# A change to a kernel

A Trainium2 kernel in raw Bass. Each change is traced through the code before it is run; then its result is given, and at the end why.

## The inputs

From the reference program:

~~~python
D_MODEL = 2048
BATCH = 1
SEQ = 256
DEPTH = 1
HEAD_DIM = 64
A_HEADS = 16
A_KV_HEADS = 4
A_WINDOW = 128
A_BLOCK = 128
B_HEADS = 8
B_BLOCK = 256
B_TOPK = 3
B_QCHUNK = 32
C_HEADS = 8
C_LATENT = 128
IDX_HEADS = 8
IDX_DIM = 32
C_TOPK_MAX = 256
C_QCHUNK = 128
REL_BUCKETS = 32
REL_MAX_DIST = 2048
N_ATTN_HEADS = A_HEADS + B_HEADS + C_HEADS
PEER_HEADS = 8
PEER_KEYS = 128
PEER_N = PEER_KEYS * PEER_KEYS
PEER_QDIM = 256
PEER_TOPK = 16
PEER_TCHUNK = 128
EPS = 1e-6
NEG = -1e30
IN_SPLITS = (A_HEADS * HEAD_DIM, A_KV_HEADS * HEAD_DIM, A_KV_HEADS * HEAD_DIM,
             B_HEADS * HEAD_DIM, B_HEADS * HEAD_DIM, B_HEADS * HEAD_DIM,
             C_HEADS * HEAD_DIM, C_LATENT, IDX_HEADS * IDX_DIM, IDX_DIM, IDX_HEADS,
             D_MODEL, D_MODEL, D_MODEL)
IN_COLS = sum(IN_SPLITS)
kernel_name = "hybrid_gated_swa_moba_dsa_peer"
_drawn_inputs = setup_inputs
def setup_inputs(seed: int = 0) -> dict:
    key = jax.random.key(seed)
    ks = jax.random.split(key, 18)
    def nrm(k, shape, scale):
        return jax.random.normal(k, shape, jnp.float32) * scale
    L = DEPTH
    return {
        "x": nrm(ks[0], (BATCH, SEQ, D_MODEL), 1.0),
        "rel_bias": nrm(ks[1], (REL_BUCKETS, N_ATTN_HEADS), 0.5),
        "g_mix": 1.0 + nrm(ks[2], (L, D_MODEL), 0.02),
        "w_in": nrm(ks[3], (L, D_MODEL, IN_COLS), D_MODEL ** -0.5),
        "a_sinks": nrm(ks[4], (L, A_HEADS), 0.5),
        "c_lat_gain": 1.0 + nrm(ks[5], (L, C_LATENT), 0.02),
        "c_w_uk": nrm(ks[6], (L, C_LATENT, C_HEADS, HEAD_DIM), C_LATENT ** -0.5),
        "c_w_uv": nrm(ks[7], (L, C_LATENT, C_HEADS, HEAD_DIM), C_LATENT ** -0.5),
        "w_br_a": nrm(ks[8], (L, A_HEADS * HEAD_DIM, D_MODEL), (A_HEADS * HEAD_DIM) ** -0.5),
        "w_br_b": nrm(ks[9], (L, B_HEADS * HEAD_DIM, D_MODEL), (B_HEADS * HEAD_DIM) ** -0.5),
        "w_br_c": nrm(ks[10], (L, C_HEADS * HEAD_DIM, D_MODEL), (C_HEADS * HEAD_DIM) ** -0.5),
        "w_out": nrm(ks[11], (L, D_MODEL, D_MODEL), D_MODEL ** -0.5),
        "g_ffn": 1.0 + nrm(ks[12], (L, D_MODEL), 0.02),
        "peer_w_q": nrm(ks[13], (L, D_MODEL, PEER_HEADS * PEER_QDIM), D_MODEL ** -0.5),
        "peer_sub_keys": nrm(ks[14], (L, PEER_HEADS, 2, PEER_KEYS, PEER_QDIM // 2), (PEER_QDIM // 2) ** -0.5),
        "peer_u": nrm(ks[15], (L, PEER_N, D_MODEL), D_MODEL ** -0.5),
        "peer_v": nrm(ks[16], (L, PEER_N, D_MODEL), 0.25),
        "g_final": 1.0 + nrm(ks[17], (D_MODEL,), 0.02),
    }
def setup_inputs(seed=0):
    import zlib
    import numpy as np
    out = dict(_drawn_inputs(seed))
    spreads = {}
    factors = {'a_sinks': 23.462, 'c_lat_gain': 5.347, 'g_ffn': 10.319, 'g_final': 7.969}
    for name, (base, spread) in spreads.items():
        noise = np.random.default_rng([zlib.crc32(name.encode()), seed]).standard_normal(out[name].shape)
        drawn = base * np.exp(spread * noise) if base else spread * noise
        out[name] = __import__('jax').numpy.asarray(drawn.astype(out[name].dtype))
    for name, factor in factors.items():
        out[name] = (out[name] * factor).astype(out[name].dtype)
    return out
~~~

## The kernel

This version passes the check below. Parts that the changes do not touch are left out, as marked.

~~~python
import math
from contextlib import ExitStack
import numpy as np
import concourse.bass as bass
from concourse import mybir
F32 = mybir.dt.float32
FR = mybir.dt.float32r
U32 = mybir.dt.uint32
ALU = mybir.AluOpType
ACT = mybir.ActivationFunctionType
AX = mybir.AxisListType
P = 128
T, D = 256, 2048
NT = T // P
NK = D // P
# ... lines 16 to 24 left out
SCALE = HD ** -0.5
IDX_SCALE = (IDX_DIM ** -0.5) * (IDX_HEADS ** -0.5)
TAKEN = -3.0e38
# ... lines 28 to 38 left out
GB = GA + D
GC = GB + D
NRAW, NHL = 4, 2
FIRST_COLS = [CL, IK, IQ, IQ + P, KA, KA + P, VA, VA + P] + [KB + P * j for j in range(4)] + [VB + P * j for j in range(4)]
N_FIRST = len(FIRST_COLS)
PAIRS = 16
TURNED = [0, 6, 7, 12, 13, 14, 15]
WIDE = 512
NWIDE = D // WIDE
# ... lines 48 to 54 left out
PICK_STEPS = 13
PICKS = PH * PTOP
GTOK = 4
# ... lines 58 to 106 left out
def pick_plan():
    plan, done = {}, PICK_STEPS
    for u in range(N_EARLY):
        open_at = [k for k in range(PTOP) if (3 <= k < 10 if u == 0 else not quiet(u, k) and not on_pe(u, k)) and (u != 7 or k < 11) and (u != 8 or k > 9)]
        count = STEPS_BY_UNIT.get(u, 26)
        for n, k in enumerate(open_at):
            upto = done + (n + 1) * count // len(open_at) - n * count // len(open_at)
            plan[u, k] = [divmod(m, PICK_STEPS) for m in range(done, upto)]
            done = upto
# ... lines 116 to 128 left out
def build(nc, x, rel_bias, g_mix, w_in, a_sinks, c_lat_gain, c_w_uk, c_w_uv, w_br_a, w_br_b, w_br_c,
# ... lines 130 to 135 left out
    def sem(name):
        return ctx.enter_context(nc.semaphore(name))
    act_hi = at("act_hi", 0, [P, NK, T], FR)
    act_lo = at("act_lo", 16, [P, NK, T], FR)
    w_hi = at("w_hi", 32, [P, NHL, NK, P], FR)
    w_lo = at("w_lo", 48, [P, NHL, NK, P], FR)
    raw = at("raw", 64, [P, NRAW, NK, P])
    raw_wide = raw[:, :, :, :].rearrange("p s (a b) c -> p s a (b c)", b=WIDE // P)
# ... lines 144 to 154 left out
    ident = at("ident", 204.5, [P, P])
    sinkb = at("sinkb", 205, [P, A_HEADS])
    stat = at("stat", 205.0625, [P, 7, 8])
# ... lines 158 to 160 left out
    xin = at("xin", 96, [P, NT, D])
    junk0 = at("junk0", 112, [P, D])
# ... lines 163 to 175 left out
    gains = at("gains", 139.5, [P, NK + 1])
# ... lines 177 to 183 left out
    x1 = at("x1", 96, [P, NT, D])
    subk = at("subk", 112, [P, 2 * PH, P])
    gffn = at("gffn", 120, [P, D])
# ... lines 187 to 189 left out
    u_ring = at("u_ring", 64, [P, RING_U, D])
    xg = at("xg", 128, [P, NT, D])
# ... lines 192 to 225 left out
    one_root = at("one_root", 205.25, [P, 1])
    part = at("part", 205.4375, [P, NT, NWIDE])
# ... lines 228 to 230 left out
    row_ring = [at(f"row_ring{i}", kib, [P, D]) for i, kib in enumerate(ROW_AT)]
    v_raw = [at(f"v_raw{i}", kib, [P, D]) for i, kib in enumerate(V_AT)]
    v_lo = [at(f"v_lo{i}", kib, [P, D], FR) for i, kib in enumerate(V_AT)]
    v_hi = [at(f"v_hi{i}", kib, [P, D], FR) for i, kib in enumerate(VH_AT)]
    c_hi = [at(f"c_hi{i}", kib, [P, NT, P], FR) for i, kib in enumerate((205.46875, 202.0625, 88, 89))]
    c_lo = [at(f"c_lo{i}", kib, [P, NT, P], FR) for i, kib in enumerate((206.46875, 204, 90, 91))]
    x1f = [at(f"x1f{t}", kib, [P, D]) for t, kib in enumerate((72, 8))]
    gfin = at("gfin", 16, [P, D])
    outst = [at(f"outst{t}", kib, [P, D]) for t, kib in enumerate((128, 168))]
    ps = ctx.enter_context(nc.psum_tensor("ps", [P, 8, 512], F32))
# ... lines 241 to 243 left out
    bias_dram = nc.dram_tensor("bias_by_distance", (32, 384), F32, kind="Internal")
    onehot_dram = nc.inline_tensor(bucket_onehots(), name="bucket_onehots").ap()
    bias_d = bias_dram.ap()
    x1_d = nc.dram_tensor("x1_kept", (P, NT, D), F32, kind="Internal").ap()
    bias_full = nc.dram_tensor("bias_by_query", (32, P, T), F32, kind="Internal").ap()
    x_in = [sem(f"x_in{t}") for t in range(NT)]
    const_in = sem("const_in")
    sink_in = sem("sink_in")
    uk_in = sem("uk_in")
    raw_in = [sem(f"raw_in{i}") for i in range(NRAW)]
    wq_in = {kib: sem(f"wq{kib}_in") for kib in sorted(set(WQ_AT))}
    ident_ok = sem("ident_ok")
    pads_ok = sem("pads_ok")
    relx_ok = sem("relx_ok")
    hi_done = sem("hi_done")
# ... lines 259 to 265 stand in the diff
    rt_ok = sem("rt_ok")
    xn_ok = sem("xn_ok")
    pre_pe = sem("pre_pe")
    pre_ev = sem("pre_ev")
    bias_out = sem("bias_out")
    bias_sk = sem("bias_sk")
    xt_pe = sem("xt_pe")
    xt_hi = sem("xt_hi")
    xt_lo = sem("xt_lo")
    cn_ok = sem("cn_ok")
    turn_pe = sem("turn_pe")
    turn_ev = sem("turn_ev")
    ct_pe = sem("ct_pe")
    ct_ev = sem("ct_ev")
    up_pe = sem("up_pe")
# ... lines 281 to 378 left out
    x_v = x[0].rearrange("(t p) d -> p t d", p=P)
    out_v = out[0].rearrange("(t p) d -> p t d", p=P)
    u_tab, v_tab = peer_u[0], peer_v[0]
    def span(start, size):
        return slice(start, start + size) if isinstance(start, int) else bass.ds(start, size)
# ... lines 384 to 395 left out
    def hi_slot(b):
        return b % NHL if b < PKEYS // 2 else b % RING
# ... lines 398 to 411 left out
                body(kind, i, i + first)
    def peeled(eng, count, body):
        body(0)
        with eng.Fori(1, count) as i:
            body(i)
    def landed(n0, j):
        if isinstance(n0, int):
            return W_INC * ((n0 + j) // NRAW + 1)
        return (W_INC // NRAW) * n0 + W_INC * (j // NRAW + 1)
    block = ctx.enter_context(nc.Block())
    @block.sync
    def _(sp):
        sp.dma_start(xin[:, 0, :], x_v[:, 0, :]).then_inc(x_in[0], 16)
        sp.dma_start(gain_rows[0:NK, :], g_mix[0].rearrange("(k p) -> k p", p=P)).then_inc(const_in, 16)
# ... lines 426 to 432 stand in the diff
        def body(kind, i, b):
            qcol = LOOPS[kind][2]
            cols = [2 * P * i + qcol, 2 * P * i + (qcol + P)]
            cols += [2 * P * b + (g + P * par) for par in range(2) for g in (GA, GB, GC)]
            for j, c in enumerate(cols):
                sp.wait_ge(lo_done, 8 * b + (N_FIRST + j - NRAW + 1))
                sp.dma_start(raw[:, j % NRAW], w_in_v[:, :, span(c, P)]).then_inc(raw_in[j % NRAW], W_INC)
        attention_bodies(sp, body)
        def branch(i):
            for j in range(NRAW):
                sp.wait_ge(lo_done, NRAW * i + (N_BR + j - NRAW + 1))
                for v, k0, k1 in br_v:
                    sp.dma_start(raw[:, j, k0:k1], v[:, :, span(P * NRAW * i + P * j, P)]).then_inc(raw_in[j], W_INC // 3)
        peeled(sp, NK // NRAW, branch)
        def project(i):
            for j in range(NRAW):
                sp.wait_ge(lo_done, NRAW * i + (N_OUT + j - NRAW + 1))
                sp.dma_start(raw_wide[:, j], w_out_v[:, NRAW * j:NRAW * (j + 1), span(WIDE * i, WIDE)]).then_inc(raw_in[j], W_INC)
        project(0)
        sp.wait_ge(m_mul, NK)
        sp.dma_start(x1[:, :, :], x_v).then_inc(x1_in, 16)
        sp.dma_start(gffn[:, :], g_ffn.to_broadcast([P, D])).then_inc(x1_in, 16)
        sp.dma_start(subk[:, :, :], peer_sub_keys[0].rearrange("h s k d -> k (h s) d")).then_inc(sk_in, 16)
        def load_wq(u):
            sp.dma_start(wq[WQ_AT[u]][:, :, :], w_q_v[:, :, 2 * P * u:2 * P * (u + 1)]).then_inc(wq_in[WQ_AT[u]], 16)
        for i in range(1, NWIDE):
            project(i)
            if i < NWIDE - 1:
                load_wq(i - 1)
        for u in range(2, 4):
            sp.wait_ge(lo_done, N_WQ - 4 + 2 * (u - 1))
            load_wq(u)
        sp.wait_ge(x1_ok, NT * NWIDE)
        sp.dma_start(x1_d, x1[:, :, :]).then_inc(x1_out, 16)
        for u in range(4, 6):
            load_wq(u)
        for u in range(6, PH):
            sp.wait_ge(blk_done, N_WQ + 2 * (u - 6) + 2)
            load_wq(u)
        v_blocks = v_tab.rearrange("(b p) d -> b p d", p=P)
        def load_v(n):
            sp.dma_start(v_raw[n % RING][:, :], v_blocks[n]).then_inc(v_in[n % RING], 16)
        sp.wait_ge(idx_ok, NU)
        sp.wait_ge(s2_ev, 2 * PH)
        load_v(0)
        sp.wait_ge(pk_pe, 2)
        load_v(2)
        sp.wait_ge(c_pe, ACT_GROUPS + 4)
        load_v(1)
        sp.wait_ge(c_pe, ACT_GROUPS + LATE_GROUPS)
        load_v(3)
        for n in range(RING, PKEYS):
            sp.wait_ge(acc_ok, n - RING + 1)
            load_v(n)
            if n == 2 * V_FEW + RING - 1:
                for t in range(NT):
                    sp.dma_start(x1f[t][:, :], x1_d[:, t, :]).then_inc(res_in[t], 16)
            if n == 3 * V_FEW + RING - 1:
                sp.dma_start(gfin[:, :], g_final.rearrange("(a d) -> a d", a=1).to_broadcast([P, D])).then_inc(fin_in, 16)
        for t in range(NT):
            for h in range(2):
                cols = slice(D // 2 * h, D // 2 * (h + 1))
                sp.wait_ge(o_ok, 2 * t + h + 1)
                sp.dma_start(out_v[:, t, cols], outst[t][:, cols]).then_inc(out_in, 16)
        sp.wait_ge(out_in, 16 * 2 * NT)
    @block.gpsimd
    def _(pool):
        nc.gpsimd.memset(ident[:, :], 0.0).then_inc(ident_ok, 1)
# ... lines 501 to 506 stand in the diff
            pool.wait_ge(b_in[g % 2], 16 * (g // 2 + 1))
            pool.wait_ge(s_read, g)
            m1 = dsa_mask[:, 0:T].unsqueeze(1).to_broadcast([P, 2, T])
            m0 = dsa_mask[:, T:3 * P].unsqueeze(1).to_broadcast([P, 2, P])
            nc.gpsimd.tensor_tensor(cbias[:, :, 0:T], bias_st[:, g % 2], m1, ALU.add).then_inc(cb_ok, 1)
            nc.gpsimd.tensor_tensor(cbias[:, :, T:3 * P], bias_st[:, g % 2, :, P:T], m0, ALU.add).then_inc(cb_ok, 1)
        pool.wait_ge(bias_out, 32)
        src = bass.AP(bias_d.tensor, P - 1, [[3 * P, 32], [-1, P], [1, T]])
        pool.dma_start(bias_full, src).then_inc(bias_sk, 16)
        pool.wait_ge(bias_sk, 16)
        for g in range(2):
            load_bias(g)
        pool.wait_ge(score_ok, 1)
        nc.gpsimd.affine_select(out=score[:, 0:T], in_=score[:, 0:T], compare_op=ALU.is_ge, fill=NEG, base=P,
# ... lines 521 to 540 left out
        pool.wait_ge(x1_ok, NT * NWIDE)
# ... lines 542 to 544 left out
        def products(n):
            pool.wait_ge(u_in[SLOT[n]], u_count(n))
            for c in range(NWIDE):
# ... lines 548 to 550 left out
                last = nc.gpsimd.tensor_tensor(cols, cols, xg[:, 1, WIDE * c:WIDE * c + WIDE], ALU.mult)
# ... lines 552 to 574 left out
                products(n - 1)
        pool.wait_ge(prod_ok, pool_dots(N_EARLY, 0))
        for n in range(2 * LATE_OPS):
            unit, k = N_EARLY + n // PTOP % N_LATE, n % PTOP
            if k == 0:
                pool.wait_ge(idx_ok, unit + 1)
            if n == 0:
                pool.wait_ge(idx_ok, NU)
            elif n == 1:
                pool.wait_ge(c_pe, ACT_GROUPS + N_PRE)
            elif n in (14, 15):
                pool.wait_ge(acc_ok, V_FEW)
            else:
                op_done(pool, n - 2 if n < 14 else n - RING)
# ... lines 589 to 594 stand in the diff
        def high(n0, j):
            wait(act, blk_done, n0 + (j - NHL + 1))
# ... lines 597 to 622 stand in the diff
            rows = ps[:, PT_BANK + r % 2, 0:T].rearrange("p (t c) -> p t c", t=NT)
            if n == 0:
                nc.scalar.activation(clat[:, :, :], rows, ACT.Copy).then_inc(turn_ev, 1)
                act.wait_ge(turn_ev, 1)
                for t in range(NT):
                    i = nc.scalar.activation(junk0[:, P * t:P * t + P], clat[:, t], ACT.Square, accum_out=stat[:, 2, t:t + 1])
                i.then_inc(ssq_ok, 1)
                root(2, 2)
            else:
                c = P * (n - 6) if n < 8 else V_B + P * (n - 12)
                nc.scalar.activation(vals[:, :, c:c + P], rows, ACT.Copy).then_inc(turn_ev, 1)
        for n in range(N_FIRST):
            act.wait_ge(blk_done, n + 1)
            if n + 2 <= N_FIRST:
                high(0, n + 2)
# ... lines 638 to 661 left out
            if n == 3:
                act.wait_ge(ct_pe, 1)
                nc.scalar.activation(cT[:, :], ps[:, T_BANK, 0:T], ACT.Copy, scale=gains[:, NK:NK + 1]).then_inc(ct_ev, 1)
# ... lines 665 to 675 left out
            if 5 <= n < 11:
# ... lines 677 to 679 left out
                nc.scalar.activation(relu_st[:, unit % 2], ps[:, S_BANK + unit % 2, :], ACT.Relu, scale=IDX_SCALE).then_inc(lg_ev, 1)
        turned(N_FIRST - 1)
        def body(kind, i, b):
            n0 = 8 * b + N_FIRST
            def gate(j):
                act.wait_ge(blk_done, n0 + (j + 1))
                nc.scalar.activation(gates[:, span(6 * T * b + T * (j - 2), T)], ps[:, J + j % 2, 0:T], ACT.Tanh,
                                     scale=0.5).then_inc(evac_done, 1)
            def queries(par):
                act.wait_ge(blk_done, n0 + (par + 1))
# ... lines 690 to 692 left out
            def exps(par):
                act.wait_ge(nm_ok, 2 * b + (par + 1))
                for hh in range(2):
                    for t in range(NT):
                        cols = slice(T, 3 * P) if t == 0 else slice(0, T)
                        ins = nc.scalar.activation(probs[:, par, hh, cols], probs[:, par, hh, cols], ACT.Exp,
                                                   bias=smax[:, par, 1, t, hh:hh + 1], accum_out=rsum[:, par, t, hh:hh + 1])
# ... lines 700 to 710 left out
            def hi(j):
                high(n0, j)
# ... lines 713 to 737 left out
        for c in range(4):
            nc.scalar.activation(act_hi[:, 4 * c:4 * c + 4], yT[:, 4 * T * c:4 * T * (c + 1)].rearrange("p (k t) -> p k t", t=T),
                                 ACT.Copy).then_inc(y_hi, 1)
        high(N_BR, 1)
        def merge(i):
            for j in range(NRAW):
                m = NRAW * i + j
                high(NRAW * i + N_BR, j + 2)
                act.wait_ge(m_sum, 2 * m + 2)
                nc.scalar.activation(mg_hi[:, span(T * m, T)], msum[:, j], ACT.Copy, scale=0.5).then_inc(m_hi, 1)
        peeled(act, NK // NRAW, merge)
        def rows_turned_x(t, c):
            act.wait_ge(ht_pe, NWIDE * t + c + 1)
# ... lines 751 to 756 left out
        for c in range(NWIDE):
            for j in range(2):
                high(NRAW * c + N_OUT, j + 2)
            if c:
                rows_turned_x(0, c - 1)
            if c < NWIDE - 1:
                for j in range(2, NRAW):
                    high(NRAW * c + N_OUT, j + 2)
            else:
                nc.scalar.activation(one_root[:, :], ident[:, 0:1], ACT.Sqrt)
            if c == NWIDE - 2:
                keys_turned(0)
            for t in range(NT):
                act.wait_ge(x1_ok, NT * c + t + 1)
                wait(act, sq_ok, 2 * c + t - 1)
                nc.scalar.activation(junk[:, t], x1[:, t, WIDE * c:WIDE * (c + 1)], ACT.Square, accum_out=part[:, t, c:c + 1]).then_inc(sq_ok, 1)
        root(3, 2)
        rows_turned_x(0, NWIDE - 1)
        def exps_of(u):
            act.wait_ge(top_ok, u + 1)
            nc.scalar.activation(ntop[:, :], ts[:, 0:1], ACT.Copy, scale=-1.0).then_inc(nt_ok, 1)
            act.wait_ge(nt_ok, u + 1)
            nc.scalar.activation(cw_all[:, span(PTOP * u, PTOP)], ts[:, :], ACT.Exp, bias=ntop[:, 0:1],
                                 accum_out=tsum[:, u:u + 1]).then_inc(ex_ok, 1)
# ... lines 781 to 785 left out
        def squared(u):
# ... lines 787 to 789 left out
            nc.scalar.activation(gel[:, 0], dots[u], ACT.Square, scale=2.0 * math.sqrt(0.044715)).then_inc(sqd_ok, 1)
        def tanh_of(u):
            act.wait_ge(arg_ok, u + 1)
            nc.scalar.activation(gel[:, 1], gel[:, 0], ACT.Tanh, scale=2.0 * math.sqrt(2.0 / math.pi)).then_inc(th_ok, 1)
# ... lines 794 to 797 left out
        for w in range(2):
# ... lines 799 to 801 left out
            nc.scalar.activation(sc_w[:, w], ps[:, S_BANK + w, 0:PKEYS], ACT.Copy, scale=stat[:, 3, 6:7]).then_inc(hq_ev, 1)
        for n in range(1, 4):
            keys_turned(n)
        for c in range(NWIDE):
            rows_turned_x(1, c)
        act.wait_ge(ht_ev, 2 * NWIDE)
        nc.scalar.activation(h2p[0], xg[:, 0], ACT.Copy, scale=stat[:, 3, 6:7]).then_inc(hp_ok, 1)
        for w in range(2 * PH):
# ... lines 810 to 814 left out
            for t in range(t0, NT):
                last = nc.scalar.activation(sc_by_tile[:, t, PKEYS * w:PKEYS * w + PKEYS], ps[:, S_BANK + w % 2, PKEYS * t:PKEYS * t + PKEYS],
                                            ACT.Copy, scale=stat[:, 3, 6 + t:7 + t])
# ... lines 818 to 825 left out
            if w == 7:
                act.wait_ge(ht_ev, 8)
                nc.scalar.activation(xg[:, 1], xg[:, 1], ACT.Copy, scale=stat[:, 3, 7:8]).then_inc(xn2_ok, 1)
# ... lines 829 to 840 left out
        def sum_of(u, k):
            act.wait_ge(prod_ok, pool_dots(u, k))
            slot = u_ring[:, SLOT[PTOP * u + k]]
            nc.scalar.activation(slot, slot, ACT.Copy, scale=0.5, accum_out=early_dots[:, u, k:k + 1]).then_inc(sum_dot, 1)
# ... lines 845 to 851 left out
        def picks_turned(tile):
# ... lines 853 to 855 left out
            else:
                for half in range(2):
                    rows = slice(HD * half, HD * half + HD)
# ... lines 859 to 861 left out
        def late_keys_turned():
            act.wait_ge(kt_pe, 1)
            for half in range(2):
                rows = slice(HD * half, HD * half + HD)
# ... lines 866 to 868 left out
        def key_ones(g):
            rows = pre[g // 4][:, g % 4]
            for m in range(GTOK):
                last = nc.scalar.activation(rows[:, m], iota_f[:, :], ACT.Abs, scale=-1.0, bias=pick2[:, 1, GTOK * g + m:GTOK * g + m + 1])
            last.then_inc(ka_ok, 1)
            act.wait_ge(ka_ok, g + 1)
            nc.scalar.activation(rows, rows, ACT.Relu, scale=-1.0, bias=one_col[:, :]).then_inc(pre_ok, 1)
# ... lines 876 to 884 left out
        def one_hots(G):
            wait(act, c_pe, G - 1)
            for key in range(2):
                for m in range(GTOK):
                    last = nc.scalar.activation(ones[:, key, G % 2, m], iota_f[:, :], ACT.Abs, scale=-1.0,
# ... lines 890 to 894 left out
            nc.scalar.activation(ones[:, :, G % 2], ones[:, :, G % 2], ACT.Relu, scale=-1.0, bias=one_col[:, :]).then_inc(re_ok, 1)
            act.wait_ge(re_ok, G + 1)
            for m in range(GTOK):
                last = nc.scalar.activation(ones[:, 0, G % 2, m], ones[:, 0, G % 2, m], ACT.Copy,
                                            scale=pickT[:, 2, GTOK * G + m:GTOK * G + m + 1])
# ... lines 900 to 936 left out
        def high_v(b):
# ... lines 938 to 940 left out
            wait(act, acc_ok, b - 1 if b < PKEYS // 2 + NHL else max(b - RING + 1, PKEYS // 2))
# ... lines 942 to 964 left out
                if n < LATE_OPS and n % PTOP == PTOP - 1:
                    squared(N_EARLY + n // PTOP)
                    tanh_of(N_EARLY + n // PTOP)
        nc.scalar.activation(one_root[:, :], one_col[:, :], ACT.Sqrt)
        for t in range(NT):
            for h in range(2):
                cols = slice(D // 2 * h, D // 2 * (h + 1))
                act.wait_ge(sum_ok, 2 * t + h + 1)
                nc.scalar.activation(outst[t][:, cols], x1f[t][:, cols], ACT.Square, accum_out=stat[:, 4 + t, h:h + 1]).then_inc(ssq_ok, 1)
            root(4 + t, 1)
    @block.vector
    def _(dve):
        def mean_root(q, cols, count, summed=False):
            s = stat[:, q]
# ... lines 979 to 985 stand in the diff
            dve.drain()
            nc.vector.tensor_tensor(s[:, 4:4 + cols], s[:, 4:4 + cols], s[:, 2:2 + cols], ALU.mult)
            dve.drain()
            nc.vector.tensor_scalar(s[:, 4:4 + cols], s[:, 4:4 + cols], -0.5, 1.5, ALU.mult, ALU.add)
            dve.drain()
            last = nc.vector.tensor_tensor(s[:, 6:6 + cols], s[:, 6:6 + cols], s[:, 4:4 + cols], ALU.mult)
# ... lines 992 to 1012 stand in the diff
            part = score[:, c0:c0 + width]
            for m, h in enumerate(heads):
                src = relu_st[:, unit % 2, width * m:width * m + width]
                if h == 0:
                    last = nc.vector.tensor_scalar(part, src, iw[:, t, h:h + 1], None, ALU.mult)
                else:
                    last = nc.vector.scalar_tensor_tensor(out=part, in0=src, scalar=iw[:, t, h:h + 1], in1=part, op0=ALU.mult, op1=ALU.add)
                if m == len(heads) - 1:
                    last.then_inc(lg_use, 1)
                dve.drain()
        def take8(t):
            part = score[:, 0:T] if t else score[:, T:3 * P]
            nc.vector.max(top8[:, :], part)
            dve.drain()
# ... lines 1027 to 1030 left out
        for n in range(N_FIRST):
            if n + 2 <= N_FIRST:
                low(0, n + 2)
            if n == 1:
                mean_root(2, 2, LATENT)
                for t in range(NT):
                    nc.vector.tensor_scalar(clat[:, t], clat[:, t], stat[:, 2, 6 + t:7 + t], None, ALU.mult).then_inc(cn_ok, 1)
# ... lines 1038 to 1047 left out
        nc.vector.tensor_scalar(dsa_mask[:, :], score[:, :], TAKEN / 2, NEG / SCALE, ALU.is_gt, ALU.mult).then_inc(mask_ok, 1)
        def body(kind, i, b):
            n0 = 8 * b + N_FIRST
            def softmax(par):
# ... lines 1052 to 1057 left out
                for hh in range(2):
                    for t in range(NT):
                        cols = slice(0, T) if t else slice(T, 3 * P)
# ... lines 1061 to 1064 left out
                        last = nc.vector.tensor_tensor_reduce(out=probs[:, par, hh, cols], in0=ps[:, S_BANK + hh, cols], in1=bias,
                                                              scale=SCALE, scalar=TAKEN, op0=ALU.add, op1=ALU.max,
                                                              accum_out=smax[:, par, 0, t, hh:hh + 1])
# ... lines 1068 to 1074 left out
                last = nc.vector.tensor_scalar(smax[:, par, 1], smax[:, par, 0], -1.0, None, ALU.mult)
# ... lines 1076 to 1080 left out
            def outputs(par):
# ... lines 1082 to 1089 left out
                nc.vector.tensor_tensor(o_st[:, :, :].rearrange("p t (h d) -> p t h d", h=2),
                                        ps[:, O_BANK, 0:2 * P].rearrange("p (t h d) -> p t h d", t=NT, h=2),
                                        rsum[:, par].unsqueeze(3).to_broadcast([P, NT, 2, HD]), ALU.mult).then_inc(o_done, 1)
            low(n0, 1)
            low(n0, 2)
            low(n0, 3)
            softmax(0)
            low(n0, 4)
            softmax(1)
            low(n0, 5)
            low(n0, 6)
            outputs(0)
            low(n0, 7)
            outputs(1)
            low(n0, 8)
        dve.wait_ge(sink_in, 16)
        attention_bodies(dve, body)
        for c in range(4):
            dve.wait_ge(y_hi, c + 1)
            nc.vector.tensor_tensor(act_lo[:, 4 * c:4 * c + 4], yT[:, 4 * T * c:4 * T * (c + 1)].rearrange("p (k t) -> p k t", t=T),
                                    act_hi[:, 4 * c:4 * c + 4].bitcast(F32), ALU.subtract).then_inc(y_lo, 1)
        low(N_BR, 1)
        def merge(i):
            for j in range(NRAW):
# ... lines 1114 to 1116 left out
                nc.vector.scalar_tensor_tensor(out=mtmp[:, j % 2, 0:2].rearrange("p g t -> p (g t)"), in0=gates[:, span(3 * T * m, 2 * T)],
                                               scalar=1.0, in1=ps[:, J + j % 2, :], op0=ALU.add, op1=ALU.mult)
                nc.vector.scalar_tensor_tensor(out=mtmp[:, j % 2, 2], in0=gates[:, span(3 * T * m + 2 * T, T)], scalar=1.0,
                                               in1=ps[:, S_BANK + j % 2, 0:T], op0=ALU.add, op1=ALU.mult).then_inc(m_mul, 1)
                low(NRAW * i + N_BR, j + 2)
                dve.wait_ge(m_hi, m + 1)
                nc.vector.scalar_tensor_tensor(out=mg_lo[:, span(T * m, T)], in0=msum[:, j], scalar=0.5,
                                               in1=mg_hi[:, span(T * m, T)].bitcast(F32), op0=ALU.mult, op1=ALU.subtract).then_inc(m_lo, 1)
        peeled(dve, NK // NRAW, merge)
        for c in range(NWIDE):
            last_one = c == NWIDE - 1
            for j in range(2 if last_one else 3):
                low(NRAW * c + N_OUT, j + 2)
# ... lines 1130 to 1132 left out
            def gained(t):
                nc.vector.tensor_tensor(xg[:, t, WIDE * c:WIDE * (c + 1)], x1[:, t, WIDE * c:WIDE * (c + 1)], gffn[:, WIDE * c:WIDE * (c + 1)],
                                        ALU.mult).then_inc(xg_ok, 1)
            if not last_one:
                cols = x1[:, :, WIDE * c:WIDE * (c + 1)]
                nc.vector.tensor_tensor(cols, cols, ps[:, 2 * (c % 2):2 * (c % 2) + 2, :], ALU.add).then_inc(x1_ok, NT)
                low(NRAW * c + N_OUT, 5)
# ... lines 1140 to 1148 left out
        dve.wait_ge(sq_ok, 2 * NWIDE)
        for t in range(NT):
            nc.vector.tensor_reduce(stat[:, 3, t:t + 1], part[:, t, :], AX.X, ALU.add)
        dve.drain()
        mean_root(3, 2, D, summed=True)
# ... lines 1154 to 1157 left out
        def pick_step(u, step):
# ... lines 1159 to 1196 left out
            elif step == 10:
                nc.vector.tensor_tensor(pick[:, :, :, :], pick[:, :, :, :], ti[:, :, :].unsqueeze(2).to_broadcast([P, 2, PTOP, PTOP]),
                                        ALU.mult)
            elif step == 11:
                nc.vector.tensor_reduce(key_all[:, :, span(PTOP * u, PTOP)], pick[:, :, :, :], AX.X, ALU.add)
            elif step == 12:
                nc.vector.scalar_tensor_tensor(out=idx_all[:, span(PTOP * u, PTOP)], in0=key_all[:, 0, span(PTOP * u, PTOP)],
                                               scalar=float(PKEYS), in1=key_all[:, 1, span(PTOP * u, PTOP)],
                                               op0=ALU.mult, op1=ALU.add).then_inc(idx_ok, 1)
        def dot(u, k):
            slot = SLOT[PTOP * u + k]
            dve.wait_ge(u_in[slot], u_count(PTOP * u + k))
            nc.vector.tensor_tensor_reduce(out=u_ring[:, slot], in0=u_ring[:, slot], in1=h2p[u // PH], scale=0.5, scalar=0.0,
                                           op0=ALU.mult, op1=ALU.add, accum_out=dots[u][:, k:k + 1]).then_inc(dot_ok, 1)
        def diagonal(u, k):
            n = pe_dots(u, k) - 1
            dve.wait_ge(mix_pe, n + 1)
            nc.vector.tensor_tensor_reduce(out=diag_st[:, :], in0=ident_r[:, :], in1=ps[:, 2 + n % 2, 0:P], scale=0.5, scalar=0.0,
                                           op0=ALU.mult, op1=ALU.add, accum_out=early_dots[:, u, k:k + 1]).then_inc(diag_ok, 1)
        def gelu_argument(u):
            par = u % 2
            dve.wait_ge(sqd_ok, u + 1)
            nc.vector.scalar_tensor_tensor(out=gel[:, 0], in0=gel[:, 0], scalar=1.0, in1=dots[u],
                                           op0=ALU.add, op1=ALU.mult).then_inc(arg_ok, 1)
        def coefficients(u):
# ... lines 1222 to 1225 left out
            nc.vector.scalar_tensor_tensor(out=coef[:, par], in0=gel[:, 1], scalar=1.0, in1=dots[u], op0=ALU.add, op1=ALU.mult)
            dve.drain()
            w = cw_all[:, span(PTOP * u, PTOP)]
            nc.vector.scalar_tensor_tensor(out=w, in0=w, scalar=rsum_u[:, 0:1], in1=coef[:, par],
                                           op0=ALU.mult, op1=ALU.mult).then_inc(cw_ok, 1)
        def weighted(keys, picks, tok):
            for m in range(GTOK):
                last = nc.vector.tensor_scalar(keys[:, m], iota_f[:, :], picks[:, 0, tok + m:tok + m + 1],
                                               picks[:, 2, tok + m:tok + m + 1], ALU.is_equal, ALU.mult)
# ... lines 1235 to 1241 left out
        for c, k in EARLY:
            if k == 0 and c % PH == 0:
                dve.wait_ge(hp_ok, c // PH + 1)
            if (c, k) == (2, 0):
                dve.wait_ge(blk_done, N_WQ + 12)
                nc.vector.tensor_scalar(ident_r[:, :], ident[:, :], stat[:, 3, 6:7], None, ALU.mult)
# ... lines 1248 to 1264 left out
        def low_v(b):
            dve.wait_ge(vh_ok, b + 1)
            nc.vector.tensor_tensor(v_lo[b % RING][:, :], v_raw[b % RING][:, :], v_hi[hi_slot(b)][:, :].bitcast(F32), ALU.subtract)
        def low_c(b, t0, t1):
            return nc.vector.tensor_tensor(c_lo[hi_slot(b)][:, t0:t1], ct[:, t0:t1, b], c_hi[hi_slot(b)][:, t0:t1].bitcast(F32), ALU.subtract)
# ... lines 1270 to 1279 left out
        def late_op(n):
            slot, unit, k = row_slot(n), N_EARLY + n // PTOP % N_LATE, n % PTOP
            dve.wait_ge(row_in[slot], 16 * row_count(n))
            if n < LATE_OPS:
                nc.vector.tensor_tensor_reduce(out=row_ring[slot][:, :], in0=row_ring[slot][:, :], in1=xg[:, 1], scale=0.5, scalar=0.0,
                                               op0=ALU.mult, op1=ALU.add, accum_out=dots[unit][:, k:k + 1]).then_inc(dot_ok, 1)
# ... lines 1286 to 1289 left out
            nc.vector.scalar_tensor_tensor(out=x1f[1][:, :], in0=row_ring[slot][:, :], scalar=cw_all[:, PTOP * unit + k:PTOP * unit + k + 1],
                                           in1=x1f[1][:, :], op0=ALU.mult, op1=ALU.add).then_inc(row_ok, 1)
# ... lines 1292 to 1303 left out
                late_op(n)
        dve.wait_ge(res_in[0], 16)
        dve.wait_ge(fin_in, 16)
        dve.drain()
        def add_half(t, h):
            cols = slice(D // 2 * h, D // 2 * (h + 1))
            dve.wait_ge(fin_pe, 2 * t + h + 1)
            nc.vector.tensor_tensor(x1f[t][:, cols], x1f[t][:, cols], ps[:, 4 * t + 2 * h:4 * t + 2 * h + 2, :].rearrange("p a b -> p (a b)"),
                                    ALU.add).then_inc(sum_ok, 1)
        def mean_square(t):
            s = stat[:, 4 + t]
            dve.wait_ge(ssq_ok, SSQ[4 + t])
            nc.vector.tensor_scalar(s[:, 3:4], s[:, 0:1], s[:, 1:2], 1.0 / D, ALU.add, ALU.mult)
            dve.drain()
# ... lines 1318 to 1324 stand in the diff
            dve.drain()
            nc.vector.tensor_scalar(s[:, 4:5], s[:, 4:5], -0.5, 1.5, ALU.mult, ALU.add)
            dve.drain()
            nc.vector.tensor_tensor(s[:, 6:7], s[:, 6:7], s[:, 4:5], ALU.mult)
            dve.drain()
        def out_half(t, h):
            cols = slice(D // 2 * h, D // 2 * (h + 1))
            nc.vector.scalar_tensor_tensor(out=outst[t][:, cols], in0=x1f[t][:, cols], scalar=stat[:, 4 + t, 6:7], in1=gfin[:, cols],
                                           op0=ALU.mult, op1=ALU.mult).then_inc(o_ok, 1)
        add_half(0, 0)
        add_half(0, 1)
        add_half(1, 0)
        mean_square(0)
        add_half(1, 1)
# ... lines 1339 to 1346 left out
    def _(pe):
        PRODUCTS = ((0, 0), (0, 1), (1, 0))
        w_parts, act_parts, mg_parts = (w_hi, w_lo), (act_hi, act_lo), (mg_hi, mg_lo)
# ... lines 1350 to 1354 left out
                for m, (wp, ap) in enumerate(PRODUCTS):
                    last = nc.tensor.matmul(out_ap, w_parts[wp][:, slot, k], act_parts[ap][:, k],
                                            start=(k == k0 and m == 0), stop=(k == k1 - 1 and m == 2))
            return last
        pe.wait_ge(ident_ok, 2)
        pe.wait_ge(const_in, 16 * 4)
        nc.tensor.transpose(ps[:, 6, 0:NK + 1], gain_rows[0:NK + 1, :], ident[0:NK + 1, 0:NK + 1]).then_inc(pre_pe, 1)
        pe.wait_ge(relx_ok, 1)
        nc.tensor.matmul(ps[0:16, 7, 0:384], relx[:, 0:16], onehot[:, 0], start=True, stop=True).then_inc(pre_pe, 1)
        nc.tensor.matmul(ps[0:16, 1, 0:384], relx[:, 16:32], onehot[:, 1], start=True, stop=True).then_inc(pre_pe, 1)
        pe.wait_ge(xn_ok, NT)
        for k in range(NK):
            wait(pe, xt_lo, k - 3)
            for t in range(NT):
# ... lines 1369 to 1375 stand in the diff
            t, heads, width = (0, range(4 * unit, 4 * unit + 4), P) if unit < 2 else (1, range(2 * unit - 4, 2 * unit - 2), T)
            for m, h in enumerate(heads):
                last = nc.tensor.matmul(ps[:, S_BANK + unit % 2, width * m:width * m + width], iqT[:, h // 4, P * t:P * t + P],
                                        ikz[:, h % 4, 0:width], start=True, stop=True)
            last.then_inc(lg_pe, 1)
        def turn(n):
            r = TURNED.index(n)
            pe.wait_ge(evac_done, n + 1)
            wait(pe, turn_ev, r - 1)
            if r == 1:
                pe.wait_ge(up_ev, 4)
            for t in range(NT):
# ... lines 1388 to 1394 stand in the diff
            if n - 1 in TURNED:
                turn(n - 1)
            if n == 3:
                pe.wait_ge(cn_ok, NT)
                for t in range(NT):
                    last = nc.tensor.transpose(ps[:, T_BANK, P * t:P * t + P], clat[:, t], ident[:, :])
                last.then_inc(ct_pe, 1)
                for t in range(NT):
                    last = nc.tensor.transpose(ps[:, O_BANK, P * t:P * t + P], ikwT[:, P * t:P * t + P], ident[:, :])
                last.then_inc(ct_pe, 1)
            if n == 4:
                pe.wait_ge(uk_in, 32)
                pe.wait_ge(ct_ev, 2)
                for j in range(2):
# ... lines 1409 to 1421 left out
        def body(kind, i, b):
            n0 = 8 * b + N_FIRST
            def weights(j):
                pe.wait_ge(lo_done, n0 + (j + 1))
                pe.wait_ge(evac_done, n0 + (j - 1))
                by_column(ps[:, J + j % 2, 0:T], j % NHL, 0, NK).then_inc(blk_done, 1)
            def scores(par):
                pe.wait_ge(q_ready, 2 * b + (par + 1))
                pe.wait_ge(evac_done, n0 + (par + 1))
# ... lines 1431 to 1436 left out
            def turn_probs(par):
                pe.wait_ge(e_done, 2 * b + (par + 1))
                wait(pe, pt_ev, 2 * b + par)
                for hh in range(2):
                    for c in range(3):
                        last = nc.tensor.transpose(ps[:, PT_BANK + hh, P * c:P * c + P], probs[:, par, hh, P * c:P * c + P], ident[:, :])
# ... lines 1443 to 1453 left out
            def turn_outs(par):
                pe.wait_ge(o_done, 2 * b + (par + 1))
                wait(pe, y_ev, 2 * b + par)
                for t in range(NT):
                    last = nc.tensor.transpose(ps[:, T_BANK, P * t:P * t + P], o_st[:, t], ident[:, :])
# ... lines 1459 to 1477 left out
        def merge(i):
            for j in range(NRAW):
                pe.wait_ge(lo_done, NRAW * i + (N_BR + j + 1))
# ... lines 1481 to 1484 left out
                by_column(ps[:, J + j % 2, 0:T], j % NHL, 0, 8, waits)
                by_column(ps[:, J + j % 2, T:2 * T], j % NHL, 8, 12, waits)
                by_column(ps[:, S_BANK + j % 2, 0:T], j % NHL, 12, NK, waits).then_inc(blk_done, 1)
        peeled(pe, NK // NRAW, merge)
        pe.wait_ge(m_mul, NK)
        def turn_xg(t, c):
            pe.wait_ge(xg_ok, NT * c + t + 1)
            for m in range(4):
                k = 4 * c + m
                last = nc.tensor.transpose(ps[:, SK_BANK + (c - t) % 4, P * m:P * m + P], xg[:, t, P * k:P * k + P], ident[:, :])
            last.then_inc(ht_pe, 1)
        def turn_keys(n):
            for m in range(4):
                last = nc.tensor.transpose(ps[:, SK_BANK + (n - 1) % 4, P * m:P * m + P], subk[:, 4 * n + m], ident[:, :])
# ... lines 1499 to 1504 left out
        for c in range(NWIDE):
            wait(pe, x1_ok, NT * (c - 1))
            for j in range(NRAW):
                pe.wait_ge(lo_done, NRAW * c + N_OUT + j + 1)
                if c == 0:
                    pe.wait_ge(m_lo, NRAW * (j + 1))
                for t in range(NT):
                    for kk in range(NRAW):
                        k = NRAW * j + kk
                        for m, (wp, ap) in enumerate(PRODUCTS):
                            last = nc.tensor.matmul(ps[:, 2 * (c % 2) + t, :], mg_parts[ap][:, T * k + P * t:T * k + P * t + P],
                                                    w_wide[wp][:, j % NHL, kk], start=(k == 0 and m == 0), stop=(k == NK - 1 and m == 2))
# ... lines 1517 to 1519 left out
                if c == NWIDE - 2 and j == 2:
                    pe.wait_ge(sk_in, 16)
                    turn_keys(0)
                if c == NWIDE - 1 and j == 2:
                    pe.wait_ge(wq_in[WQ_AT[0]], 16)
                    pe.wait_ge(x1_ok, NT * (NWIDE - 1))
                    pe.wait_ge(ht_ev, NWIDE - 1)
                    query_part(0, slice(0, P), 0, 12)
        query_part(1, slice(0, P), 0, 12)
        pe.wait_ge(sk_ev, 1)
        turn_xg(0, NWIDE - 1)
        pe.wait_ge(ht_ev, NWIDE)
        for w in range(2):
            query_part(w, slice(0, P), 12, NK).then_inc(hq_pe, 1)
# ... lines 1534 to 1536 left out
        pe.wait_ge(x1_ok, NT * NWIDE)
# ... lines 1538 to 1542 left out
        for c in range(NWIDE):
# ... lines 1544 to 1546 left out
        pe.wait_ge(ht_ev, 2 * NWIDE)
        for j in range(2):
            query_part(j, slice(P, T), 0, NK).then_inc(blk_done, 1)
# ... lines 1550 to 1553 left out
        for w in range(2, 2 * PH):
            pe.wait_ge(wq_in[WQ_AT[w // 2]], 16 * WQ_TURN[w // 2])
            pe.wait_ge(qp_ev, w - 1)
            query_part(w, slice(0, T), 0, NK).then_inc(blk_done, 1)
# ... lines 1558 to 1565 left out
        def pe_dot(u, k):
            n, slot = pe_dots(u, k) - 1, SLOT[PTOP * u + k]
            pe.wait_ge(u_in[slot], u_count(PTOP * u + k))
            for g in range(4):
                wait(pe, rt_ev, 4 * n + g - 1)
                for m in range(4):
                    last = nc.tensor.transpose(ps[:, g % 2, P * m:P * m + P], u_ring[:, slot, P * (4 * g + m):P * (4 * g + m) + P], ident[:, :])
# ... lines 1573 to 1582 left out
        def turn_picks(tile):
            pe.wait_ge(cw_ok, N_EARLY if tile else PH)
            if tile:
                for half in range(2):
                    cols = slice(PICKS - HD * half, 2 * PICKS - HD * half)
                    last = nc.tensor.transpose(ps[:, 3 - half, 0:P], cw_all[:, cols], ident[:, :])
            else:
                for m, src in enumerate((key_all[:, 0, 0:PICKS], key_all[:, 1, 0:PICKS], cw_all[:, 0:PICKS])):
                    last = nc.tensor.transpose(ps[:, 5, P * m:P * m + P], src, ident[:, :])
            last.then_inc(pk_pe, 1)
        def turn_late_keys():
            pe.wait_ge(idx_ok, NU)
            for half in range(2):
                for key in range(2):
                    last = nc.tensor.transpose(ps[:, 4, T * half + P * key:T * half + P * key + P],
                                               key_all[:, key, PICKS - HD * half:2 * PICKS - HD * half], ident[:, :])
# ... lines 1599 to 1611 left out
        def late_matrices(g, par):
# ... lines 1613 to 1616 left out
            for m in range(GTOK):
                for half in range(2):
                    rows = slice(HD * half, HD * half + HD)
# ... lines 1620 to 1658 left out
        add_block(0, (NHL, RING), first=True)
        with pe.Fori(1, PKEYS // RING // 2) as i:
            add_block(i, (NHL, RING))
# ... lines 1662 to 1666 left out
def kernel(**inputs):
# ... lines 1668 to 1677 left out
    args.append(nc.dram_tensor("out_0", (1, T, D), F32, kind="ExternalOutput").ap())
# ... lines 1679 to 1681 left out
~~~

## The check

Each version is built for the chip and then run in the instruction-level simulator with its race detector on. The run must end, and the outputs must be finite and agree with the reference within bounds. A version can fail by a data race, a semaphore race, a deadlock, NaN or inf, wrong values, a read of memory that it has not written, or a refusal by the build. The simulator fills memory that was never written with NaN and refuses most reads of bytes that still belong to an earlier tile. The race detector takes semaphore waits and drains, with what follows from them, as order. Queue order serves between TensorE's matmuls and transposes, except in the row-tile case below; on another engine it does not order a compute instruction's write after an earlier compute instruction's read, whatever the distance. It also counts as data races, when nothing orders them, two engines on one PSUM bank and 32-partition quadrant, reads included; two matmuls from different row tiles of one tiling mode into one bank and quadrant; and two Pool instructions in which different Q7 cores both read or both write the same 16 partitions, the cores being counted from each operand's start partition. A wait on an engine's compute instruction covers its earlier compute instructions. Most reads of SBUF or PSUM bytes last written under another tensor's name are refused, padding included.

## Change 1, to the kernel above

~~~diff
--- before.py
+++ after.py
@@ -259,7 +259,9 @@
     lo_done = sem("lo_done")
     blk_done = sem("blk_done")
     evac_done = sem("evac_done")
-    SSQ = {0: 1, 1: 2, 2: 3, 4: 5, 5: 7}
+    SSQ = {0: 2, 2: 3, 4: 5, 5: 7}
+    ROOT = {0: 1, 2: 2, 3: 3, 4: 4, 5: 5}
+    lo0_ok = sem("lo0_ok")
     sq_ok = sem("sq_ok")
     ssq_ok = sem("ssq_ok")
     ve_ok = sem("ve_ok")
@@ -426,7 +428,6 @@
         sp.dma_start(gain_rows[NK:NK + 1, :], c_lat_gain).then_inc(const_in, 16)
         sp.dma_start(onehot[:, :, :], onehot_dram).then_inc(const_in, 16)
         sp.dma_start(relx[0:BUCKETS, :], rel_bias).then_inc(const_in, 16)
-        sp.dma_start(xin[:, 1, :], x_v[:, 1, :]).then_inc(x_in[1], 16)
         for n, c in enumerate(FIRST_COLS):
             wait(sp, lo_done, n - NRAW + 1)
             sp.dma_start(raw[:, n % NRAW], w_in_v[:, :, c:c + P]).then_inc(raw_in[n % NRAW], W_INC)
@@ -501,6 +502,12 @@
         pool.wait_ge(ident_ok, 1)
         nc.gpsimd.affine_select(out=ident[:, :], in_=ident[:, :], compare_op=ALU.not_equal, fill=1.0, base=0,
                                 pattern=[[-1, P]], channel_multiplier=1).then_inc(ident_ok, 1)
+        for c in range(NWIDE):
+            if c == 0:
+                pool.wait_ge(hi_done, 1)
+            chunk = slice(4 * c, 4 * c + 4)
+            last = nc.gpsimd.tensor_tensor(w_lo[:, 0, chunk], raw[:, 0, chunk], w_hi[:, 0, chunk].bitcast(F32), ALU.subtract)
+        last.then_inc(lo0_ok, 1)
         def load_bias(g):
             pool.dma_start(bias_st[:, g % 2], bias_full[2 * g:2 * g + 2].rearrange("h p s -> p h s")).then_inc(b_in[g % 2], 16)
         def mask_bias(g):
@@ -589,6 +596,7 @@
             gather(row_ring[row_slot(n)][:, :], u_tab if n < LATE_OPS else v_tab, unit, k).then_inc(row_in[row_slot(n)], 16)
     @block.scalar
     def _(act):
+        act.dma_start(xin[:, 1, :], x_v[:, 1, :]).then_inc(x_in[1], 16)
         act.dma_start(sinkb[:, :], a_sinks.to_broadcast([P, A_HEADS])).then_inc(sink_in, 16)
         act.dma_start(w_uk[:, :], c_w_uk[0].rearrange("c h d -> c (h d)")).then_inc(uk_in, 16)
         act.dma_start(w_uv[:, :], c_w_uv[0].rearrange("c h d -> c (h d)")).then_inc(uk_in, 16)
@@ -597,26 +605,28 @@
             act.wait_ge(raw_in[j % NRAW], landed(n0, j))
             nc.scalar.activation(w_hi[:, j % NHL], raw[:, j % NRAW], ACT.Copy).then_inc(hi_done, 1)
         def root(q, cols):
-            act.wait_ge(ve_ok, q + 1)
+            act.wait_ge(ve_ok, ROOT[q])
             nc.scalar.activation(stat[:, q, 4:4 + cols], stat[:, q, 2:2 + cols], ACT.Sqrt).then_inc(rt_ok, 1)
+        act.wait_ge(ident_ok, 2)
+        nc.scalar.activation(one_root[:, :], ident[:, 0:1], ACT.Sqrt)
         for t in range(NT):
             act.wait_ge(x_in[t], 16)
             wait(act, ssq_ok, t)
-            nc.scalar.activation(junk0[:, :], xin[:, t], ACT.Square, accum_out=stat[:, t, 0:1]).then_inc(ssq_ok, 1)
-            root(t, 1)
+            nc.scalar.activation(junk0[:, :], xin[:, t], ACT.Square, accum_out=stat[:, 0, t:t + 1]).then_inc(ssq_ok, 1)
+        root(0, 2)
         high(0, 0)
         act.wait_ge(pre_pe, 1)
         nc.scalar.activation(gains[:, :], ps[:, 6, 0:NK + 1], ACT.Copy).then_inc(pre_ev, 1)
+        for k in range(NK):
+            act.wait_ge(xt_pe, k + 1)
+            nc.scalar.activation(act_hi[:, k], ps[:, 2 + k % 4, 0:T], ACT.Copy, scale=gains[:, k:k + 1]).then_inc(xt_hi, 1)
+        high(0, 1)
         act.wait_ge(pre_pe, 3)
         nc.scalar.activation(bias_rows[:, 0], ps[0:16, 7, 0:384], ACT.Copy, scale=1.0 / SCALE).then_inc(pre_ev, 1)
         nc.scalar.activation(bias_rows[:, 1], ps[0:16, 1, 0:384], ACT.Copy, scale=1.0 / SCALE).then_inc(pre_ev, 1)
         act.wait_ge(pre_ev, 3)
         act.dma_start(bias_d[0:16, :], bias_rows[:, 0]).then_inc(bias_out, 16)
         act.dma_start(bias_d[16:32, :], bias_rows[:, 1]).then_inc(bias_out, 16)
-        for k in range(NK):
-            act.wait_ge(xt_pe, k + 1)
-            nc.scalar.activation(act_hi[:, k], ps[:, 2 + k % 4, 0:T], ACT.Copy, scale=gains[:, k:k + 1]).then_inc(xt_hi, 1)
-        high(0, 1)
         def turned(n):
             r = TURNED.index(n)
             act.wait_ge(turn_pe, r + 1)
@@ -979,7 +989,7 @@
             if not summed:
                 dve.wait_ge(ssq_ok, SSQ[q])
             nc.vector.tensor_scalar(s[:, 2:2 + cols], s[:, 0:cols], 1.0 / count, EPS, ALU.mult, ALU.add).then_inc(ve_ok, 1)
-            dve.wait_ge(rt_ok, q + 1)
+            dve.wait_ge(rt_ok, ROOT[q])
             nc.vector.reciprocal(s[:, 6:6 + cols], s[:, 4:4 + cols])
             dve.drain()
             nc.vector.tensor_tensor(s[:, 4:4 + cols], s[:, 6:6 + cols], s[:, 6:6 + cols], ALU.mult)
@@ -992,21 +1002,21 @@
             if summed:
                 last.then_inc(r_ok, 1)
             dve.drain()
-        def low(n0, j):
+        def low(n0, j, done=1):
             dve.wait_ge(hi_done, n0 + (j + 1))
-            nc.vector.tensor_tensor(w_lo[:, j % NHL], raw[:, j % NRAW], w_hi[:, j % NHL].bitcast(F32), ALU.subtract).then_inc(lo_done, 1)
+            nc.vector.tensor_tensor(w_lo[:, j % NHL], raw[:, j % NRAW], w_hi[:, j % NHL].bitcast(F32), ALU.subtract).then_inc(lo_done, done)
         nc.vector.memset(relx[BUCKETS:BUCKETS + 1, :], NEG).then_inc(relx_ok, 1)
         nc.vector.memset(ikz[:, :, :], 0.0).then_inc(pads_ok, 1)
         nc.vector.memset(q_st[:, :, :, :], 0.0).then_inc(pads_ok, 1)
+        mean_root(0, 2, D)
         for t in range(NT):
-            mean_root(t, 1, D)
-            nc.vector.tensor_scalar(xin[:, t], xin[:, t], stat[:, t, 6:7], None, ALU.mult).then_inc(xn_ok, 1)
-        low(0, 0)
+            nc.vector.tensor_scalar(xin[:, t], xin[:, t], stat[:, 0, 6 + t:7 + t], None, ALU.mult).then_inc(xn_ok, 1)
         for k in range(NK):
             dve.wait_ge(xt_hi, k + 1)
             nc.vector.scalar_tensor_tensor(out=act_lo[:, k], in0=ps[:, 2 + k % 4, 0:T], scalar=gains[:, k:k + 1],
                                            in1=act_hi[:, k].bitcast(F32), op0=ALU.mult, op1=ALU.subtract).then_inc(xt_lo, 1)
-        low(0, 1)
+        dve.wait_ge(lo0_ok, 1)
+        low(0, 1, 2)
         def add_logits(unit):
             dve.wait_ge(lg_ev, unit + 1)
             t, heads, width, c0 = (0, range(4 * unit, 4 * unit + 4), P, T) if unit < 2 else (1, range(2 * unit - 4, 2 * unit - 2), T, 0)
@@ -1318,7 +1328,7 @@
             nc.vector.tensor_scalar(s[:, 2:3], s[:, 3:4], EPS, None, ALU.add).then_inc(ve_ok, 1)
         def inverse_root(t):
             s = stat[:, 4 + t]
-            dve.wait_ge(rt_ok, 5 + t)
+            dve.wait_ge(rt_ok, ROOT[4 + t])
             nc.vector.reciprocal(s[:, 6:7], s[:, 4:5])
             dve.drain()
             nc.vector.scalar_tensor_tensor(out=s[:, 4:5], in0=s[:, 6:7], scalar=s[:, 6:7], in1=s[:, 2:3], op0=ALU.mult, op1=ALU.mult)
@@ -1369,7 +1379,6 @@
                 last = nc.tensor.transpose(ps[:, 2 + k % 4, P * t:P * t + P], xin[:, t, P * k:P * k + P], ident[:, :])
             last.then_inc(xt_pe, 1)
         pe.wait_ge(xt_lo, NK)
-        pe.wait_ge(pre_ev, 3)
         def logits(unit):
             pe.wait_ge(evac_done, 4)
             wait(pe, lg_ev, unit - 1)
@@ -1388,7 +1397,12 @@
                 last = nc.tensor.transpose(ps[:, PT_BANK + r % 2, P * t:P * t + P], turn_st[:, r % 2, P * t:P * t + P], ident[:, :])
             last.then_inc(turn_pe, 1)
         for n in range(N_FIRST):
-            pe.wait_ge(lo_done, n + 1)
+            if n == 0:
+                pe.wait_ge(lo0_ok, 1)
+            else:
+                pe.wait_ge(lo_done, n + 1)
+            if n == 1:
+                pe.wait_ge(pre_ev, 3)
             wait(pe, evac_done, n - 1)
             bank, slot = ps[:, J + n % 2], n % NHL
             by_column(bank[:, 0:T], slot, 0, NK).then_inc(blk_done, 1)
~~~

### Trace

1. Hunks in order.
 - Semaphores: `SSQ` becomes {0:2, 2:3, 4:5, 5:7}; new `ROOT` table; new `lo0_ok`.
 - SP: the load of `xin[:, 1]` is removed. ACT: the same load now comes first, still incrementing `x_in[1]` by 16.
 - Pool: four `tensor_tensor` subtracts make `w_lo[:, 0]` from `raw[:, 0]` and `w_hi[:, 0]`, after `hi_done` 1; the last increments `lo0_ok`.
 - ACT: `root` waits `ve_ok` at `ROOT[q]`; a new Sqrt goes into `one_root`; both sums of squares land in `stat[:, 0, 0:2]`, followed by one `root(0, 2)`. The 16 `act_hi` evacuations and `high(0, 1)` move ahead of the bias rows and of `act.wait_ge(pre_ev, 3)`.
 - DVE: `rt_ok` thresholds come from `ROOT`; `low` takes an increment `done`; one `mean_root(0, 2, D)`; `low(0, 0)` is gone; `dve.wait_ge(lo0_ok, 1)` and `low(0, 1, 2)` are added.
 - PE: `pre_ev` 3 moves from before the blocks to n == 1; block 0 waits `lo0_ok` instead of `lo_done` 1.

2. Counts of `ssq_ok`. The two squares give 1 and 2, the clat square (only its last instruction increments) gives 3, and four final halves give 4 to 7. `SSQ` asks 2, 3, 5, 7. All four match.

3. Counts of `ve_ok` and `rt_ok`. One increment each for q = 0, 2, 3, 4, 5 gives 1 to 5, which equals `ROOT`. In the final part `inverse_root(t)` waits `ROOT[4 + t]`, 4 then 5. These agree.

4. Row 0 of `stat`. With cols = 2, the sums sit in 0:2, mean plus EPS in 2:4, the root in 4:6 and the reciprocal in 6:8. The row has 8 columns. The scaling reads `stat[:, 0, 6 + t:7 + t]` after the `dve.drain()` that ends `mean_root`. It fits.

5. Does the new `one_root` write harm `stat`? `stat` starts at 205.0625 KiB, and 205.25 is 192 bytes later, row 6 column 0. The printed uses take rows 0, 2, 3, 4 and 5. Its source `ident` is covered by `act.wait_ge(ident_ok, 2)`, whose second increment is the Pool select. No conflict appears here.

6. `junk0` is written twice on ACT in the loop over the two x squares. `wait(act, ssq_ok, t)` with t = 1 waits for the first Square, so the overwrite is ordered.

7. Pool subtracts. Inputs: `raw[:, 0]` was loaded before `high(0, 0)` ran, as its `raw_in[0]` wait shows, and `hi_done` 1 comes from that activation. Operands are all SBUF, so Pool may touch them. The four chunks are disjoint (k 0-3, 4-7, 8-11, 12-15). The Trainium skill says consecutive Pool instructions do not synchronise the Q7 cores, but each chunk keeps the same partitions for inputs and output and reads nothing another chunk wrote. A wait on the last covers the earlier ones. Earlier contents of 48-56 KiB under other names are in left-out lines.

8. Reuse of slot 0. SP's n = 4 load into `raw[:, 0]` waits `lo_done` 1. `lo_done` now jumps 0 to 2 when `low(0, 1, 2)` finishes, and DVE has waited `lo0_ok` before it, so the Pool read is finished. SP's n = 5 waits 2, which covers the read of `raw[:, 1]`. Then `low(0, 2)` gives 3, as before. `high(0, 2)` overwrites `w_hi[:, 0]` after `blk_done` 1, and PE's block 0 waited `lo0_ok`. `low(0, 2)` waits `hi_done` 3, hence follows that block. Slot 0 is closed.

9. Deadlock question. ACT: `x_in`, squares 1 and 2, `root` needs `ve_ok` 1 from DVE, which needs `ssq_ok` 2. DVE then needs `rt_ok` 1, given by that root. `xn_ok` reaches 2 and PE transposes k = 0 to 3 without a positive `xt_lo` wait; k = 4 wants `xt_lo` 1. ACT evacuates, then DVE subtracts. After k = 15, ACT runs `high(0, 1)`, whose blk wait is 0, and PE runs block 0 on `lo0_ok`. For n = 1, PE needs `pre_ev` 3; ACT needs only `pre_pe` 3, already given. No cycle.

10. PSUM. The bias matmuls use banks 7 and 1, the transposed x banks 2 to 5, gains bank 6. Block 0 goes to `ps[:, J + 0]` and block 1 to `ps[:, J + 1]`. The value of `J` is left out. The moved `pre_ev` wait before n = 1 fits J = 0, where only block 1 meets bank 1.

11. Waits moved by the ACT reorder. Before the change the sequence was: write `gains` (`pre_ev` 1), write two bias rows (`pre_ev` 2, 3), `act.wait_ge(pre_ev, 3)`, two DMAs, then the loop reading `scale=gains[:, k:k + 1]`. That wait covered both the DMA sources and the same-engine read of `gains`. Now the sequence is `nc.scalar.activation(gains[:, :], ps[:, 6, 0:NK + 1], ACT.Copy).then_inc(pre_ev, 1)`, then `act.wait_ge(xt_pe, k + 1)`, then the activation with `scale=gains[:, 0:1]`. ACT waits `pre_ev` nowhere in between.

12. Could `xt_pe` 1 carry the order indirectly? PE's k = 0 transposes follow `ident_ok` 2, `const_in` 64, `relx_ok` 1 and `xn_ok` 2. `xn_ok` comes from DVE after `rt_ok` 1, which ACT's `root(0, 2)` signals before `high(0, 0)` and before the `gains` copy. None of those follows the completion of `gains`. PE's only `pre_ev` wait is now at n == 1, after every xT transpose. So k = 0 to 3 have no chain. From k = 4, `xt_lo` 1 follows DVE's wait on `xt_hi` 1, an ACT instruction later than `gains`, and that chain covers it.

13. Is queue order enough on ACT? The Trainium skill records that a ScalarE accumulator output used as the next operation's `scale` operand is read stale without a semaphore, and that AWS's compiler treats a same-engine read after write as needing one. Here no engine instruction separates the `gains` copy from the k = 0 evacuation. The kernel puts waits at other such places, such as `act.wait_ge(turn_ev, 1)` before reading `clat` and `act.wait_ge(nt_ok, u + 1)` before `bias=ntop`. The k = 0 read therefore races with the write.

14. DVE's read of `gains` waits `xt_hi` k + 1, an ACT instruction after the copy, so it is covered by the rule on earlier instructions. The bias rows keep `act.wait_ge(pre_ev, 3)` before their DMAs.

15. Weighing: the counters, slot reuse and liveness close on the printed lines. One access does not: the SBUF write of `gains` followed by its scale read on ACT, an adjacent pair in every schedule, without the wait that formerly ordered it. The race detector should report it as a data race on the first pass through the loop. Wrong values would be second, only if stale bytes were read. What leaves room for a pass is a detector that takes queue order on ACT as enough for a read after a write. The forecast is a data race.

Verdict before the run: it fails with a data race (chance of passing: 14 in 100).

### Result

The version failed with a data race.

~~~text
RaceCondition: Single-core race (core 0)
READ(gains_86) without proper synchronization with prior op WRITE(gains_86) which is Activation instruction #10, but this READ is only synchronized with Activation instructions through #8.
Prior Instruction I-2375 : ACT Activation wait:S[pre_pe]>=1 out=[dt.float32@gains_86_set:[[17, 128], [1, 17]]] in=[dt.float32@ps_set+3072:[[4096, 128], [1, 17]], 0, 1, 0] func=ActivationFunctionType.Copy  update:S[pre_ev]++1
Current Instruction I-2377 : ACT Activation wait:S[xt_pe]>=1 out=[dt.float32r@act_hi_49_set:[[4096, 128], [1, 256]]] in=[dt.float32@ps_set+1024:[[4096, 128], [1, 256]], 0, dt.float32@gains_86_set:[[17, 128], [1, 1]], 0] func=ActivationFunctionType.Copy  update:S[xt_hi]++1
~~~

## Trying a fix

Step 11 found this fault: the WRITE is I-2375, Activation instruction #10, which increments `pre_ev`; the READ is I-2377, the k = 0 `act_hi` evacuation, which waits on `xt_pe` 1 and is synchronized only through #8. A `pre_ev` wait at 1 before the loop is missing.

~~~diff
--- before.py
+++ after.py
@@ -618,4 +618,5 @@
         act.wait_ge(pre_pe, 1)
         nc.scalar.activation(gains[:, :], ps[:, 6, 0:NK + 1], ACT.Copy).then_inc(pre_ev, 1)
+        act.wait_ge(pre_ev, 1)
         for k in range(NK):
             act.wait_ge(xt_pe, k + 1)
~~~

The `gains` copy is the first increment of `pre_ev`, so the wait at 1 orders it before every scale read. Increments 2 and 3 follow that wait on ACT, so no semaphore race arises, and the copy needs only `pre_pe` 1, so no cycle forms. The moved bias rows and Pool subtracts rest partly on left-out placements; a second race hidden there is the remaining risk. A pass is likelier. Chance of passing: 80 in 100.

The patched version passed the check.

The run confirms that with the wait at 1 before the loop the version passes the whole check; the patched version was not run on a chip. The patch cures the fault: it supplies the completion of the copy that the scale reads need, and gives up only issuing the first evacuation before that copy completes. Every hunk of the change stays, though no run tested one alone. The printed lines show no second place to mend.

## Why change 1 failed

The deciding rule, from the message and the Trainium skill's VectorE page, is that queue order alone on ScalarE or VectorE does not protect a read after a write. Before the change `act.wait_ge(pre_ev, 3)`, between copy and loop, protected these lines. The page's measured stale read on ScalarE, on trn2, is of an accumulator output used as the next `scale`; for an ordinary copy output there, harm on a chip is possible but was not run.

The trace in hindsight. The forecast of a data race was right. Steps 11 and 12 decided it and hold: the first found the displaced wait, the second followed `xt_pe` 1 back only to `root(0, 2)`. The result settles the doubt left in step 15: the detector does not take ACT queue order as enough for a read after a write. Step 7 left the earlier owners of 48-56 KiB open and step 10 rested on the unprinted `J`. The patched version keeps both places as they are and passes, so neither fails this check.

To carry over. When work on ScalarE or VectorE is reordered, list what each moved wait covered, including a same-engine write read later by any operand, such as `scale`, and check that a remaining semaphore chain or drain covers that write's completion.
